# A change to a kernel

A Trainium2 kernel in raw Bass. Each change is traced through the code before it is run; then its result is given, and at the end why.

## The inputs

From the reference program:

~~~python
D_MODEL = 1024
BATCH = 1
SEQ = 256
DEPTH = 1
N_HEADS_A = 8
HEAD_DIM = 64
WIDTH_A = N_HEADS_A * HEAD_DIM
IDX_HEADS = 8
IDX_DIM = 64
TOPK_MAX = 256
N_HEADS_B = 8
WIDTH_B = N_HEADS_B * HEAD_DIM
N_BUCKETS = 32
MAX_DISTANCE = 128
PEER_HEADS = 8
N_KEYS = 128
N_EXPERTS = N_KEYS * N_KEYS
PEER_QDIM = 256
PEER_HALF = PEER_QDIM // 2
PEER_TOPK = 16
Q_BLOCK = 128
TOK_CHUNK = 128
EPS = 1e-6
IN_SPLIT_SIZES = (WIDTH_A, WIDTH_A, WIDTH_A,
                  IDX_HEADS * IDX_DIM, IDX_DIM, IDX_HEADS,
                  WIDTH_B, WIDTH_B, WIDTH_B,
                  D_MODEL, D_MODEL)
IN_WIDTH = 3 * WIDTH_A + IDX_HEADS * IDX_DIM + IDX_DIM + IDX_HEADS + 3 * WIDTH_B + 2 * D_MODEL
MEM_LEN = 256
CONV_CH = D_MODEL // 4
MOBA_WIDTH = D_MODEL // 2
N_MOBA_HEADS = MOBA_WIDTH // HEAD_DIM
GLA_WIDTH = D_MODEL // 4
N_GLA_HEADS = 4
GLA_DV = GLA_WIDTH // N_GLA_HEADS
GLA_DK = GLA_DV // 2
GLA_KEY_WIDTH = N_GLA_HEADS * GLA_DK
GLA_GATE_RANK = 16
GLA_CHUNK = 64
def setup_inputs(seed=0):
    out = dict(first_inputs(seed))
    for name, value in second_inputs(seed + 1).items():
        if name != "x":
            out[name + "_2"] = value
    return out
def setup_inputs(seed=0):
    import zlib
    import numpy as np
    out = dict(_drawn_inputs(seed))
    spreads = {}
    factors = {'b_ada': 3.869,
     'norm1_g': 3.13,
     'norm2_g': 2.907,
     'sc_conv_b_2': 6.102,
     'gla_b_gate_2': 8.0,
     'gla_norm_g_2': 4.015,
     'norm_xattn_g_2': 8.0,
     'norm_mem_g_2': 7.302,
     'ffn_conv_b_2': 23.552,
     'norm_ffn_g_2': 8.0}
    for name, (base, spread) in spreads.items():
        noise = np.random.default_rng([zlib.crc32(name.encode()), seed]).standard_normal(out[name].shape)
        drawn = base * np.exp(spread * noise) if base else spread * noise
        out[name] = __import__('jax').numpy.asarray(drawn.astype(out[name].dtype))
    for name, factor in factors.items():
        out[name] = (out[name] * factor).astype(out[name].dtype)
    return out
~~~

## The kernel

This version passes the check below. Parts that the changes do not touch are left out, as marked.

~~~python
import math
from contextlib import ExitStack
import numpy as np
import concourse.bass as bass
from concourse import mybir
from concourse.alu_op_type import AluOpType as ALU
ACT = mybir.ActivationFunctionType
F32 = mybir.dt.float32
U32 = mybir.dt.uint32
F32R = mybir.dt.float32r
F16 = mybir.dt.float16
AX = mybir.AxisListType.X
T = 256
NC = 2048
UNIT = 1024
NEG = -1.0e30
LOW = -3.0e38
GONE = -3.4e38
EPS = 1e-6
# ... lines 20 to 25 stand in the diff
        self.e = e
        self.met = {}
    def wait_ge(self, sem, v):
        if self.met.get(id(sem), 0) < v:
            self.e.wait_ge(sem, v)
            self.met[id(sem)] = v
class Tally:
    def __init__(self, sem):
        self.sem = sem
# ... lines 35 to 39 left out
class Jobs:
# ... lines 41 to 44 left out
    def step(self, n=3):
# ... lines 46 to 51 left out
def flat(ap):
    return ap.rearrange("p a b -> p (a b)")
def tri3(ap, n):
    return ap.rearrange("p (a b) -> p a b", a=n)
class Plan:
    def __init__(self):
        self.units = []
        self.part = {}
        self.at = {}
    def add(self, name, n, where, kind="split"):
        for _ in range(n):
            j = self.part.get(name, 0)
            self.part[name] = j + 1
            self.at[name, j] = len(self.units)
            self.units.append((name, j, where, kind))
    def slots(self, sets):
        n = len(self.units)
        turn, last, uses = {}, {}, {}
        self.slot, self.use, self.slot_prev = [0] * n, [0] * n, [None] * n
        for i, (_, _, where, _) in enumerate(self.units):
# ... lines 72 to 76 left out
    def buffers(self, ring_of, lead_of, late, free):
        n = len(self.units)
        self.buf, self.buf_prev = [None] * n, [None] * n
        self.hi_no, self.raw_no = [0] * n, [0] * n
        last, at, hi, raw = {}, {}, 0, 0
        order, newest, before = {}, None, ()
        for i, (_, _, _, kind) in enumerate(self.units):
            if kind == "raw":
                raw += 1
                self.raw_no[i] = raw
                continue
            hi += 1
            self.hi_no[i] = hi
            ring = ring_of(i)
            if ring not in order:
                known = sorted((x for x in ring if x in before and x != newest), key=last.get)
                new = [x for x in ring if x not in before]
                order[ring] = ([x for x in new if x in free] + known + [x for x in ring if x == newest]
                               + [x for x in new if x not in free])
                before = ring
            k = at.get(ring, 0)
            at[ring] = k + 1
            b = newest = order[ring][k % len(ring)]
            self.buf[i], self.buf_prev[i] = b, last.get(b)
            last[b] = i
        self.hi_at, self.lo_at = [[] for _ in range(n)], [[] for _ in range(n)]
        m = 0
        for i in range(n):
            while m < n and m <= i + lead_of(i) and (self.buf_prev[m] is None or self.buf_prev[m] < i):
                if self.units[m][3] != "raw":
                    self.hi_at[i].append(m)
                    self.lo_at[late.get(m, min(i + 1, m) if m > i else i)].append(m)
                m += 1
            assert m > i, i
    def lows(self, on_pool):
        self.lo_pool = [k != "raw" and on_pool(i) for i, (_, _, _, k) in enumerate(self.units)]
        self.lo_no = [0] * len(self.units)
        v = g = 0
        for i, (_, _, _, k) in enumerate(self.units):
# ... lines 116 to 123 left out
    def products(self, stages):
# ... lines 125 to 130 left out
        for s in stages:
# ... lines 132 to 157 left out
            else:
                _, name = s
                n += 1
                self.block_no[name, taken[name]] = n
# ... lines 162 to 169 stand in the diff
            P.add(nm, 1, "far")
            P.add("w_ada", 1, "far", "raw")
    P.add("w_pa", 4, "far")
# ... lines 173 to 177 left out
    P.add("w2_mq", 1, "four")
    for nm, k in [("w2_mq", 3), ("w2_mk", 4), ("w2_lr", 1), ("w2_mv", 4), ("w2_gk", 2), ("w2_gv", 2),
                  ("w2_cc", 2), ("w2_ch", 2), ("w2_cb", 2), ("w2_go", 2), ("w2_o", 8), ("w2_xl", 1), ("w2_xq", 2), ("w2_xv", 2), ("w2_xo", 2), ("w_up", 43), ("w_dn", 22)]:
# ... lines 181 to 202 stand in the diff
    P.products(
        [("lin", "w_qi", 4, 8), ("one", "w_ki"), ("lin", "w_qb", 4, 8), ("lin", "w_kb", 4, 8), ("nat", "w_vb", 512),
         ("lin", "w_qa", 4, 8), ("lin", "w_ka", 4, 8), ("nat", "w_va", 512), ("lin", "w_g", 16, 8), ("lin", "w_pb", 8, 4),
# ... lines 206 to 211 left out
EVAC = [("w_qi", 2, "A", 1), ("w_ki", 1, "A", 3), ("w_qb", 2, "A", 1), ("w_kb", 2, "A", 1), ("w_vb", 2, "A", 1),
        ("w_qa", 2, "A", 1), ("w_ka", 2, "A", 1), ("w_va", 2, "A", 1), ("w_g", 8, "A", 1), ("w_pb", 4, "V", 1), ("w_pa", 4, "V", 1),
        ("w_o", 4, "V", 2), ("w_pq", 8, "A", 1), ("u", 64, "A", 1), ("w2_xk", 1, "A", 1), ("fn", 4, "V", 2),
# ... lines 215 to 221 stand in the diff
        ring = RINGS.get(name, (0, 1))
        for p in range(blocks):
# ... lines 224 to 239 left out
def square_row(q, k):
    return ROW[k % 4] if q in (0, 3) or k == 0 else (3, 4, 0)[(k - 1) % 3]
def adds_before(q):
    return sum(ADDS[:q])
def sums_before(q):
    return sum(SUMS[:q])
# ... lines 246 to 266 left out
def build(nc, A, out, scratch, x_kept):
    with ExitStack() as ctx:
        V, S, G, TE, SP = nc.vector, nc.scalar, nc.gpsimd, nc.tensor, nc.sync
        P = stream_plan()
        U = P.units
        EV = evac_counts()
        bank_of, att_bank = block_banks(), attention_banks()
        def sb(name, shape, dt=F32, where=ctx):
            return where.enter_context(nc.sbuf_tensor(name, shape, dt))
        def sem(name):
            return ctx.enter_context(nc.semaphore(name))
        ringb = sb("ringb", [128, 4, UNIT])
        split = sb("split", [128, 3, 2, UNIT], F32R)
        xT = sb("xT", [128, 8, T])
        mod = sb("mod", [128, 48])
        H_all = sb("H", [128, 16 + 16 * T], F32R)
        H = H_all[:, 0:16 * T].rearrange("p (z k t) -> p z k t", z=2, k=8)
        cst = sb("cst", [128, 768])
        vecs = sb("vecs", [128, A["vecs"].shape[1]])
        sm = sb("sm", [128, 160])
        sb("gap6", [128, 16])
        rT = sb("rT", [128, 5, T])
        banks = []
        for i in (0, 1, 2, 3, 4, 6, 7):
            bank = ctx.enter_context(nc.psum_tensor(f"bank{i}", [128, 1024 if i == 4 else 512], F32))
            banks += [bank[:, 0:512], bank[:, 512:1024]] if i == 4 else [bank]
            if i == 4:
                cond_ps = bank[:, :]
        with ExitStack() as ph:
            far = sb("far", [128, 3, UNIT], where=ph)
            PA = sb("PA", [128, 20624], where=ph)
            Yb = sb("Yb", [128, 2, 4, T], F32R, where=ph)
            Ya = sb("Ya", [128, 2, 4, T], F32R, where=ph)
            sb("gap0", [128, 16], where=ph)
            zbuf = sb("zbuf", [128, 2, 3, 384], where=ph)
# ... lines 302 to 307 stand in the diff
        with ExitStack() as ph:
            sb("gap5", [128, 3 * UNIT + 16], where=ph)
            U1_all = sb("U1", [128, 2, 8, T + 64], F32R, where=ph)
        far2 = sb("far2", [128, 6, UNIT])
        with ExitStack() as ph:
            sb("gap1", [128, 16], where=ph)
            Ym = sb("Ym", [128, 2, 8, T], F32R, where=ph)
            MH = sb("MH", [128, 2, 8, T], F32R, where=ph)
# ... lines 316 to 325 left out
        def pieces(t, *sizes):
            at, got = 0, []
# ... lines 328 to 332 left out
        ident, ones, tri_gt = cst[:, 0:128], cst[:, 128:256], cst[:, 256:384]
        up_strict, bd64, iota = cst[:, 384:512], cst[:, 512:640], cst[:, 640:768]
        up2 = up_strict.rearrange("p (o i) -> p o i", o=1).broadcast_to((128, 2, 128))
        qiT, kiT, qaT, kaT, va, qbT, kbT, vb, sg, bm, madd, relw, sc_a = pieces(
# ... lines 337 to 339 left out
        relb, wk = relw[:, 0:2048], relw[:, 2048:2304]
        xs3 = tri3(relb, 8)
# ... lines 342 to 347 stand in the diff
        def diagonals(z):
            return tri3(z, 3)[:, 0:3:2, :]
# ... lines 350 to 362 left out
        skt = PR[:, 80 * 256:80 * 256 + 2048]
        cpn = rT[:, 4, :]
# ... lines 365 to 371 stand in the diff
        t_col = [rt[:, i, :].bitcast(F16).rearrange("p (a i b) -> p a i b", a=2, b=2) for i in range(2)]
        iota2 = rt[:, 2, 0:128].bitcast(F16).rearrange("p (i b) -> p i b", b=2)
# ... lines 374 to 380 left out
        fn, s2 = sc_b[:, 0:2048], sc_b[:, 2048:2304]
        gf2 = tri3(sc_g[:, 0:1024], 8)
        uv = tri3(uT, 2)
        xqT = ctmp
# ... lines 385 to 391 stand in the diff
            return (bufs2 if n >= XL0 else bufs1)[P.buf[n]]
        VO = A["voff"]
        def vec(name, j, n=1):
            o = VO[name] + j
            return vecs[:, o:o + n]
        slot_in = [sem(f"slot_in{i}") for i in range(13)]
        vecs_in, cst_in, x_in, oh_in, rb_in, sk_in, mem_in, bmm_in, wg_in, bg_in, gc_in = (
# ... lines 399 to 404 stand in the diff
            sem(n) for n in ("sq_done", "sq_add", "sq_sum", "rt_done", "nw_done", "r_done", "n_t", "n_hi", "n_lo", "n_keep"))
        sq_pair = sem("sq_pair")
# ... lines 407 to 410 left out
        b_rep, b_mm, b_cp = sem("b_rep"), sem("b_mm"), sem("b_cp")
# ... lines 412 to 424 left out
        g_p, g_a, g_v, g_g = sem("g_p"), sem("g_a"), sem("g_v"), sem("g_g")
        cv_z, cv_c, cv_hi, cv_lo = sem("cv_z"), sem("cv_c"), sem("cv_hi"), sem("cv_lo")
# ... lines 427 to 433 stand in the diff
            return (ev_a if eng == "A" else ev_v, n)
        eps = sm[:, 124:125]
# ... lines 436 to 438 left out
        def recip(q):
            return banks[2][:, T:2 * T] if q == 3 else rT[:, 0, :] if q == 4 else banks[7][:, T:2 * T]
# ... lines 441 to 444 left out
        first_pq = [banks[bank_of["w_pq", c]] for c in (0, 2)]
        shift1 = mod[:, 24:32].rearrange("p (k o) -> p k o", o=1).broadcast_to((128, 8, 2))
# ... lines 447 to 453 stand in the diff
        def bias_m(h, t, W):
            a = 0 if t == 0 else 128
# ... lines 456 to 466 left out
        def tensor_program(t):
            jobs = Jobs()
            freed = [None] * 8
            st = {"pos": 0}
            def mm(o, l, r, start, stop):
                return TE.matmul(o, l, r, start=start, stop=stop, skip_group_check=True)
            def mm3(o, l, r, start, stop):
                mm(o, l[0], r[0], start, False)
                mm(o, l[0], r[1], False, False)
                return mm(o, l[1], r[0], False, stop)
            def claim(b):
                if freed[b]:
                    t.wait_ge(*freed[b])
                return banks[b]
            def unit(name, conc=3):
                while U[st["pos"]][0] == "w_ada":
                    st["pos"] += 1
                n = st["pos"]
                assert U[n][0] == name, (U[n], name)
                st["pos"] += 1
                jobs.step(conc)
                if P.lo_pool[n]:
                    t.wait_ge(lo_g, P.lo_no[n])
                else:
                    t.wait_ge(lo_v, P.lo_no[n])
                return buf(n)
# ... lines 493 to 556 left out
            def one(name, rhs, need, p=0):
                wh, wl = unit(name)
                b = bank_of[name, p]
                claim(b)
                for k in range(8):
                    need(k)
                    last = mm3(banks[b][:, 0:T], (wh[:, k * 128:(k + 1) * 128], wl[:, k * 128:(k + 1) * 128]), rhs(k), k == 0, k == 7)
                last.then_inc(pe_done, 1)
                freed[b] = evac(name, p)
# ... lines 566 to 572 left out
            def sum_up(q, src, first, last):
                mm(banks[7][:, 0:T], ones, src, first, last).then_inc(sq_sum, 1)
# ... lines 575 to 583 left out
            def attend(att, need, need_v=None):
# ... lines 585 to 587 left out
                def scores(p):
# ... lines 589 to 592 left out
                    for i in range(2):
                        for it in two:
                            pair, tt, par = its[it]
                            W = 128 * att["nk"](tt)
# ... lines 597 to 603 left out
                def turned(it):
                    pair, tt, par = its[it]
                    nk = att["nk"](tt)
                    L, _, _ = lane(att, it)
# ... lines 608 to 653 left out
                    turned(it)
                    yield
# ... lines 656 to 665 stand in the diff
                    t.wait_ge(oh_in, 16)
                    t.wait_ge(b_rep, h + 1)
                    mm(o[:, 0:384], ohs[:, 512 + 128 * h:640 + 128 * h], ohs[:, 0:384], True, True).then_inc(b_mm, 1)
                    freed[bias_bank[h]] = (b_cp, h + 1)
            def spread_cond():
                t.wait_ge(c_one, 1)
                t.wait_ge(cond_done, 1)
# ... lines 673 to 696 stand in the diff
                last.then_inc(wi_t, 1)
                freed[b] = (wi_v, 1)
# ... lines 699 to 704 stand in the diff
                        t.wait_ge(*evac("w_ki", 0))
                        for i in range(2):
# ... lines 707 to 1067 left out
        def scalar_program(s):
            jobs = Jobs()
            st = {"pos": 0}
            def splits():
                for m in P.hi_at[st["pos"]]:
                    s.wait_ge(slot_in[P.slot[m]], 16 * P.use[m])
                    if P.buf_prev[m] is not None:
                        s.wait_ge(pe_done, P.unit_no[P.buf_prev[m]])
                    if P.buf[m] == 7:
                        s.wait_ge(c_lo, 128)
                    elif m >= XL0 and P.buf[m] >= 3:
                        s.wait_ge(ev_v, EV["w2_o" if P.buf[m] < 5 else "w2_xo", 3][1])
                    S.copy(buf(m)[0], slots[P.slot[m]]).then_inc(hi_done, 1)
                st["pos"] += 1
            def unit(name, conc=3):
                while U[st["pos"]][0] == "w_ada":
                    splits()
                assert U[st["pos"]][0] == name, (U[st["pos"]], name)
                splits()
                jobs.step(conc)
            def units(name, n, conc=3):
                for _ in range(n):
                    unit(name, conc)
# ... lines 1091 to 1093 left out
            def copy_out(name, p, dst, width=512, rows=128):
                S.copy(dst, take_out(name, p)[0:rows, 0:width]).then_inc(ev_a, 1)
            def lin_copy(name, ncols, dst):
                for p in range(ncols // 2):
                    units(name, 2)
                    copy_out(name, p, dst[:, p * 512:(p + 1) * 512])
# ... lines 1100 to 1105 left out
            def square(q, k, src):
                if k == 0 and q:
                    if q != 5:
# ... lines 1109 to 1118 stand in the diff
                S.activation(square_at(q, k), src, ACT.Square, scale=1.0 / 32).then_inc(sq_done, 1)
            def high(q, j):
                both, n = unscaled(q)
                s.wait_ge(c_half, 4)
                S.activation(both[:, 0, j, :], xT[:, j, :], ACT.Identity, scale=gain_of(q, j)).then_inc(un_hi, 1)
            def squares(q, name):
                def later(c):
# ... lines 1126 to 1131 left out
                    if q == 1:
                        for i in (2 * c, 2 * c + 1):
                            S.activation(U1[:, 0, i, 0:T], xT[:, i, :], ACT.Identity, scale=sm[:, 24 + i:25 + i]).then_inc(q_hi, 1)
# ... lines 1135 to 1161 left out
            def norm(*a, **k):
                for _ in norm_steps(*a, **k):
                    pass
            def attend(att, first_need):
                its = items(att)
                i0 = att["i0"]
                def exps(it):
                    pair, tt, par = its[it]
                    W = 128 * att["nk"](tt)
                    L, _, stt = lane(att, it)
                    if att["bias"]:
                        s.wait_ge(a_mx, i0 + it + 1)
                        src, scale = L[:, :, 0:W], 1.0
                    else:
                        s.wait_ge(a_ng, it + 1)
                        src, scale = tri3(banks[att_bank[i0 + it, "s"]][:, :], 2)[:, :, 0:W], 0.125
                    for i in range(2):
                        S.activation(L[:, i, 0:W], src[:, i, :], ACT.Exp, bias=stt[:, i:i + 1], scale=scale,
                                     accum_out=stt[:, 4 + i:5 + i]).then_inc(a_e, 1)
                def turned(it):
                    pair, tt, par = its[it]
                    W = 128 * att["nk"](tt)
# ... lines 1184 to 1190 left out
                def heads_out(it):
                    if it % 4 == 3:
                        s.wait_ge(a_av, i0 + it + 1)
                        for i in range(2):
                            j = att["y0"] + 2 * (it // 4) + i
                            S.copy(att["Y"][:, 0, j, :], banks[2 + i][:, 0:T]).then_inc(a_yh, 1)
                n = len(its)
                for k in range(n + 4):
# ... lines 1199 to 1205 left out
                        exps(k)
                    if 0 <= k - 3 < n:
# ... lines 1208 to 1245 stand in the diff
                for tt in range(2):
                    W = 128 * (tt + 1)
# ... lines 1248 to 1550 left out
            for c in range(22):
# ... lines 1552 to 1557 left out
                for j in range(2 if c < 21 else 1):
                    i = 2 * c + j
                    S.activation(ftmp[:, c % 4, j * 256:(j + 1) * 256], o[:, j * T:(j + 1) * T], ACT.Identity, bias=vec("f_b", i),
                                 scale=vec("f_w", 88 + i)).then_inc(f_id, 1)
# ... lines 1562 to 1570 left out
        def vector_program(v):
            jobs = Jobs()
            st = {"pos": 0, "low": 0, "ada": 0, "past": 0}
            def lows_until(n):
                while st["low"] < n:
                    for m in P.lo_at[st["low"]]:
                        if not P.lo_pool[m]:
                            hi, lo = buf(m)
                            v.wait_ge(hi_done, P.hi_no[m])
                            V.tensor_tensor(lo, slots[P.slot[m]], hi.bitcast(F32), ALU.subtract).then_inc(lo_v, 1)
                    st["low"] += 1
# ... lines 1582 to 1586 left out
            def mod_part(g):
                c = 8 * PARTS[g - 1]
                v.wait_ge(ada_done, 8 * g)
                v.wait_ge(vecs_in, 16)
                V.tensor_tensor(mod[:, c:c + 8], made[:, 8 * g - 8:8 * g], vec("b_ada", c, 8), ALU.add).then_inc(mod_done, 1)
            def ada_add(n):
                a = st["ada"]
                st["ada"] += 1
                w = slots[P.slot[n]]
# ... lines 1596 to 1604 stand in the diff
                if st["past"] >= 24 and st["past"] % 8 == 0:
                    mod_part(st["past"] // 8)
                lows()
                if st["ada"] == st["past"]:
                    ada_add(n)
                st["past"] += 1
            def unit(name, conc=3, ahead=False):
                while U[st["pos"]][0] == "w_ada":
                    ada_unit()
                assert U[st["pos"]][0] == name, (U[st["pos"]], name)
                lows()
                if st["pos"] < len(U) and U[st["pos"]][0] == "w_ada":
                    ada_add(st["pos"])
                if ahead:
                    lows_ahead()
                jobs.step(conc)
            def units(name, n, conc=3):
                for _ in range(n):
                    unit(name, conc)
# ... lines 1624 to 1637 left out
            def norm_steps(i, src, gain, shift=None):
                both = MH if i == 2 else H
# ... lines 1640 to 1653 left out
            def norm(*a, **k):
                for _ in norm_steps(*a, **k):
                    pass
# ... lines 1657 to 1674 left out
            def attend(att, first_need):
                its = items(att)
                i0, l0 = att["i0"], att["l0"]
                def soft(it):
                    pair, tt, par = its[it]
                    W = 128 * att["nk"](tt)
                    L, _, stt = lane(att, it)
                    L = L[:, :, 0:W]
# ... lines 1683 to 1690 left out
                        V.scalar_tensor_tensor(out=L, in0=o, scalar=0.125, in1=att["bias"](4 * pair + par, tt, W),
                                               op0=ALU.mult, op1=ALU.add).then_inc(a_l, 1)
# ... lines 1693 to 1698 left out
                def weigh(it):
                    pair, tt, par = its[it]
                    W = 128 * att["nk"](tt)
# ... lines 1702 to 1713 left out
                            V.tensor_tensor(att["Y"][:, 1, j, :], banks[2 + i][:, 0:T], att["Y"][:, 0, j, :].bitcast(F32), ALU.subtract).then_inc(a_yl, 1)
# ... lines 1715 to 1725 left out
                for k in range(n + 4):
                    if k + 1 < n:
                        soft(k + 1)
                    if k < n:
                        weigh(k)
# ... lines 1731 to 1740 stand in the diff
            v.wait_ge(vecs_in, 16)
            gains = vecs[:, VO["norm1_g"]:VO["final_norm_g"] + 8]
            V.tensor_scalar(gains, gains, -0.5, None, ALU.mult).then_inc(c_half, 1)
            V.tensor_scalar(vec("gla_norm_g", 0), vec("gla_norm_g", 0), -0.5, None, ALU.mult).then_inc(c_half, 1)
            v.wait_ge(c_half, 2)
            V.scalar_tensor_tensor(out=g4, in0=vec("final_g", 0, 8), scalar=4.0, in1=vec("final_g", 0, 8), op0=ALU.mult, op1=ALU.mult).then_inc(c_half, 1)
# ... lines 1747 to 1770 stand in the diff
                v.wait_ge(wi_t, 1)
                V.tensor_scalar(tri3(sm[:, 48:64], 2), tri3(banks[3][:, 0:256], 2)[:, :, 64:72], (64 ** -0.5) * (8 ** -0.5), None, ALU.mult).then_inc(wi_v, 1)
                for tt in range(2):
                    W = 128 * (tt + 1)
# ... lines 1775 to 1857 left out
            for c in range(4):
# ... lines 1859 to 1861 left out
                v.wait_ge(*evac("w_g", 4 + c))
# ... lines 1863 to 1867 left out
            for c in range(4):
# ... lines 1869 to 1871 left out
                V.tensor_tensor(g, o[:, :], g, ALU.mult).then_inc(ev_v, 1)
                v.wait_ge(*evac("w_pa", c))
# ... lines 1874 to 1880 stand in the diff
            v.wait_ge(mod_prep, 4)
            def low1(tiles):
                for j in tiles:
                    v.wait_ge(q_hi, j + 2)
                    V.scalar_tensor_tensor(out=U1[:, 1, j, 0:T], in0=xT[:, j, :], scalar=sm[:, 24 + j:25 + j], in1=U1[:, 0, j, 0:T].bitcast(F32),
                                           op0=ALU.mult, op1=ALU.subtract).then_inc(q_lo, 1)
            for c in range(4):
                units("w_o", 2)
                if c == 0:
                    v.wait_ge(q_hi, 1)
                    V.tensor_tensor(U1[:, 1, :, T:T + 2], shift1, U1[:, 0, :, T:T + 2].bitcast(F32), ALU.subtract).then_inc(q_lo, 1)
# ... lines 1892 to 2117 left out
                V.tensor_tensor(tri3(mqT[:, p * 512:(p + 1) * 512], 2), tri3(take_out("w2_mq", p), 2),
                                s2.rearrange("p (a t) -> p a t", a=1).broadcast_to((128, 2, T)), ALU.mult).then_inc(ev_v, 1)
# ... lines 2120 to 2306 left out
        def gpsimd_program(g):
            jobs = Jobs()
            st = {"pos": 0}
            def units(n):
                for _ in range(n):
                    for m in P.lo_at[st["pos"]]:
                        if P.lo_pool[m]:
                            hi, lo = buf(m)
                            g.wait_ge(hi_done, P.hi_no[m])
                            G.tensor_tensor(lo, slots[P.slot[m]], hi.bitcast(F32), ALU.subtract).then_inc(lo_g, 1)
                    st["pos"] += 1
                    jobs.step()
            def all_units(name):
                units(P.part[name])
            def add_steps(q):
                acc = squares_sum
                for k in range(1, ADDS[q] + 1):
# ... lines 2324 to 2326 left out
                    G.tensor_tensor(acc, acc if k > 1 else rT[:, square_row(q, 0), :], rT[:, square_row(q, k), :], ALU.add).then_inc(sq_add, 1)
                    yield
# ... lines 2329 to 2341 stand in the diff
            g.wait_ge(skew_out, 16 * 8)
            for h in range(8):
                fl = scratch[h].rearrange("p n -> (p n)")
                src = fl[127:127 + 128 * 383].rearrange("(p n) -> p n", n=383)
                G.dma_start(bm3[:, h, 128:384], src[:, 0:256]).then_inc(skew_in, 16)
            for tt in range(2):
                W = 128 * (tt + 1)
# ... lines 2349 to 2456 left out
def constants():
    p = np.arange(128)
    f = np.float32
    cst = np.concatenate([
        np.eye(128), np.ones((128, 128)), (p[:, None] > p[None, :]), (p[None, :] > p[:, None]),
        (p[:, None] // 64 == p[None, :] // 64), np.broadcast_to(p[None, :], (128, 128))], 1).astype(f)
    oh = np.zeros((32, 384), f)
# ... lines 2464 to 2480 left out
def tiles(w, kt, per):
# ... lines 2482 to 2484 left out
def rows(w, width):
    kk = NC // width
    a = w.reshape(8 // kk, kk, 128, width).transpose(0, 2, 1, 3)
    return np.ascontiguousarray(a.reshape(8 // kk, 128, NC))
# ... lines 2489 to 2501 stand in the diff
    A["w_ki"] = tiles(pad(np.concatenate([part[4], part[5]], 1), 128), 8, 1)
    A["w_va"], A["w_vb"] = rows(part[2], 512), rows(part[8], 512)
    A["w_qb"], A["w_kb"] = tiles(part[6], 8, 2), tiles(part[7], 8, 2)
    A["w_g"] = tiles(np.concatenate([part[9], part[10]], 1), 8, 2)
    A["w_pa"], A["w_pb"] = tiles(f["w_proj_a"][0], 4, 4), tiles(f["w_proj_b"][0], 4, 4)
    A["w_o"] = tiles(f["w_out"][0], 8, 2)
    A["w_pq"] = tiles(f["peer_wq"][0], 8, 2)
# ... lines 2509 to 2516 left out
    A["w2_mq"], A["w2_mk"], A["w2_mv"] = tiles(p2[3], 8, 2), tiles(p2[4], 8, 2), rows(p2[5], 512)
# ... lines 2518 to 2523 left out
    A["w2_xk"], A["w2_xl"], A["w2_xv"] = tiles(kv[:, 0:128], 8, 1), tiles(kv[:, 128:256], 8, 1), rows(kv[:, 256:512], 256)
    A["w2_xo"] = tiles(f["xattn_wo_2"][0], 2, 8)
    def ag(a):
        x, y = a[:, :2752], a[:, 2752:]
        both = np.concatenate([x[:, :2688].reshape(-1, 21, 1, 128), y[:, :2688].reshape(-1, 21, 1, 128)], 2).reshape(-1, 5376)
        return pad(np.concatenate([both, x[:, 2688:], y[:, 2688:]], 1), 5632)
    A["w_up"] = tiles(ag(f["ffn_w_up_2"][0]), 8, 2)
# ... lines 2531 to 2557 left out
    A, feeds = {}, {}
    for name, a in arrays.items():
        A[name] = nc.dram_tensor(f"in_{name}", a.shape, mybir.dt.from_np(a.dtype), kind="ExternalInput").ap()
# ... lines 2561 to 2569 left out
~~~

## The check

Each version is built for the chip and then run in the instruction-level simulator with its race detector on. The run must end, and the outputs must be finite and agree with the reference within bounds. A version can fail by a data race, a semaphore race, a deadlock, NaN or inf, wrong values, a read of memory that it has not written, or a refusal by the build. The simulator fills memory that was never written with NaN and refuses most reads of bytes that still belong to an earlier tile.

## Change 1, to the kernel above

~~~diff
--- before.py
+++ after.py
@@ -20,6 +20,9 @@
 UP16 = 32768.0
 DOWN16 = 1.0 / 32768.0
 PARTS = (1, 0, 2, 3, 4, 5)
+START = ["w_ada", "w_ada", "w_qi"] * 4 + ["w_ada"] * 4 + ["w_ki"] + ["w_ada"] * 4
+FIRST = [((0, 1, 2), (0, 1)), "table", ((0, 1, 2), (2,)), "table", ((3,), (0, 1, 2)), "table", ((0, 1, 2, 3), (3,)), "table",
+         ((4,), (0, 1, 2, 3)), "table", ((5,), (0, 1, 2, 3)), ((0, 1, 2, 3, 4, 5), (4,)), "table", ((6,), range(5)), ((7,), range(5))]
 UNSCALED_UP = 2
 class Port:
     def __init__(self, e):
@@ -162,8 +165,9 @@
                 unit_end(name)
 def stream_plan():
     P = Plan()
-    P.add("w_ada", 16, "far", "raw")
-    for nm, k in [("w_qi", 4), ("w_ki", 1), ("w_qb", 4), ("w_kb", 4), ("w_vb", 4)]:
+    for nm in START:
+        P.add(nm, 1, "far", "raw" if nm == "w_ada" else "split")
+    for nm, k in [("w_qb", 4), ("w_kb", 4), ("w_vb", 4)]:
         P.add(nm, k, "far")
     for nm, k in [("w_qa", 4), ("w_ka", 4), ("w_va", 4), ("w_g", 16), ("w_pb", 4)]:
         for _ in range(k):
@@ -181,22 +185,23 @@
         P.add(nm, k, "far2")
     P.slots({"far": range(7), "four": range(4), "far2": list(range(7, 13)) + list(range(4))})
     QA0 = P.at["w_qa", 0]
-    PQ0, U0, PA0, UP0, QI0 = P.at["w_pq", 0], P.at["u", 0], P.at["w_pa", 0], P.at["w_up", 0], P.at["w_qi", 0]
+    PQ0, U0, PA0, UP0, QB0 = P.at["w_pq", 0], P.at["u", 0], P.at["w_pa", 0], P.at["w_up", 0], P.at["w_qb", 0]
     XK0 = P.at["w2_xk", 0]
     XL0 = P.at["w2_xl", 0]
+    ring_start = (0, 1, 2, 3, 8, 9, 10)
     ring4, ring3, ring3x, ring6, ring7 = tuple(range(4)), tuple(range(3)), (0, 1, 2, 7), (0, 1, 2, 7, 3, 4), (0, 1, 2, 7, 3, 4, 5)
     def ring_of(i):
-        return ring7 if i >= UP0 else ring6 if i >= XL0 else ring3x if i >= XK0 else ring3 if i >= PQ0 + 4 else ring4
+        return ring7 if i >= UP0 else ring6 if i >= XL0 else ring3x if i >= XK0 else ring3 if i >= PQ0 + 4 else ring4 if i >= QB0 + 2 else ring_start
     def lead_of(i):
-        return 0 if i < QI0 - 1 else 4 if QA0 - 2 <= i < PA0 else 3 if i < PQ0 + 3 else 2 if i < XK0 - 2 else 3 if i < XL0 else 4 if i < XL0 + 2 else 5 if i < UP0 else 6
-    P.buffers(ring_of, lead_of, {QI0 + 2: QI0 + 1}, (7,))
+        return 0 if i < QB0 - 2 else 2 if i == QB0 - 2 else 4 if QA0 - 2 <= i < PA0 else 3 if i < PQ0 + 3 else 2 if i < XK0 - 2 else 3 if i < XL0 else 4 if i < XL0 + 2 else 5 if i < UP0 else 6
+    P.buffers(ring_of, lead_of, {}, (7,))
     first = [P.at["w_pq", j] for j in range(4)] + [P.at["w2_xq", j] for j in range(2)] + list(range(UP0, UP0 + 4))
     O0, DN6 = P.at["w2_o", 0], P.at["w_dn", 6]
     busy = [P.at["v", 92], P.at["v", 95], UP0 + 4]
     def on_pool(i):
         if i in first or i in busy or O0 <= i < UP0 or i >= DN6:
             return False
-        if QI0 <= i < QI0 + 2:
+        if i < QB0:
             return True
         return i >= UP0 and i % 3 == 0
     P.lows(on_pool)
@@ -215,7 +220,7 @@
         ("w2_mq", 2, "V", 1), ("w2_mk", 2, "A", 1), ("w2_lr", 1, "A", 1), ("w2_mv", 2, "A", 1), ("w2_gk", 1, "A", 1), ("w2_gv", 2, "A", 1),
         ("w2_cc", 1, "A", 1), ("w2_ch", 1, "V", 1), ("w2_cb", 1, "V", 1), ("w2_go", 1, "A", 1), ("w2_o", 4, "V", 2), ("w2_xl", 1, "A", 1), ("w2_xq", 2, "V", 1), ("w2_xv", 1, "A", 1),
         ("w2_xo", 4, "V", 2), ("w_dn", 4, "V", 2)]
-RINGS = {"w_pq": (4, 5, 6), "u": (4, 5, 6, 7), "w2_xk": (6,), "w2_xl": (4, 5), "w2_xv": (2,), "fn": (4, 5, 0, 1), "w2_mq": (4, 5), "w_vb": (2, 3), "w2_mv": (2, 3), "w_up": (0, 1, 2, 3), "w_dn": (4, 5)}
+RINGS = {"w_ki": (2,), "w_pq": (4, 5, 6), "u": (4, 5, 6, 7), "w2_xk": (6,), "w2_xl": (4, 5), "w2_xv": (2,), "fn": (4, 5, 0, 1), "w2_mq": (4, 5), "w_vb": (2, 3), "w2_mv": (2, 3), "w_up": (0, 1, 2, 3), "w_dn": (4, 5)}
 def block_banks():
     out, n = {}, 0
     for name, blocks in [e[:2] for e in EVAC] + [("w_up", 22)]:
@@ -302,6 +307,9 @@
             split1 = sb("split1", [128, 1, 2, UNIT], F32R, where=ph)
             cond = sb("cond", [128, 2 * UNIT], where=ph)
         with ExitStack() as ph:
+            sb("gap7", [128, 3 * UNIT + 1312], where=ph)
+            split6 = sb("split6", [128, 2, UNIT], F32R, where=ph)
+        with ExitStack() as ph:
             PR = sb("PR", [128, 128 * 256], where=ph)
             cpw = sb("cpw", [128, 640], where=ph)
             rt = sb("rt", [128, 3, 256], where=ph)
@@ -342,6 +350,7 @@
         ohs = sc_a[0:32, :]
         cond_row, ones_row = sc_a[0:1, 1536:2560], sc_a[0:1, 2560:2688]
         cond_all, made = cond[:, 0:UNIT], cond[:, UNIT:UNIT + 48]
+        ones_first, scaled_x = bm[:, 0:256], banks[6][:, 0:T]
         zs = [flat(zbuf[:, i, :, :]) for i in range(2)] + [relw[:, 0:1152], relw[:, 1152:2304]]
         zs = [[z[:, i * 384:(i + 1) * 384] for i in range(3)] for z in zs]
         U1 = U1_all[:, :, :, 0:T + 2]
@@ -365,7 +374,7 @@
         xTf = flat(xT[:, :, :])
         cp2, cpa = tri3(cpw[:, 0:256].bitcast(U32), 2), cpw[:, 256:384].bitcast(U32)
         gp = tri3(cpw[:, 0:512].bitcast(F16), 4)
-        tb = [z.bitcast(F16) for z in (flat(rT[:, 0:4, :]), xTf[:, 0:1024], xTf[:, 1024:2048])]
+        tb = [z.bitcast(F16) for z in (flat(rT[:, 0:4, :]), xTf[:, 32:1056], xTf[:, 1056:2048])]
         io16 = tb[0][:, 0:2048]
         t_row = [z[:, 0:512].rearrange("p (a i b) -> p a i b", a=2, b=2) for z in tb]
         t_gate = [z[:, 512:1536].rearrange("p (z a i b) -> p z a i b", z=2, a=2, b=2) for z in tb]
@@ -385,7 +394,8 @@
         slots = [ringb[:, i, :] for i in range(4)] + [far[:, i, :] for i in range(3)] + [far2[:, i, :] for i in range(6)]
         bufs = [(split[:, i, 0, :], split[:, i, 1, :]) for i in range(3)]
         last_buf = [(split5[:, 0, :], split5[:, 1, :])]
-        bufs1 = bufs + [(split1[:, 0, 0, :], split1[:, 0, 1, :])] + 3 * [None] + last_buf
+        bufs1 = bufs + [(split1[:, 0, 0, :], split1[:, 0, 1, :])] + 3 * [None] + last_buf + [
+            (flat(Y[:, 0, :, :]), flat(Y[:, 1, :, :])) for Y in (Yb, Ya)] + [(split6[:, 0, :], split6[:, 1, :])]
         bufs2 = bufs + [(split4[:, i, 0, :], split4[:, i, 1, :]) for i in range(4)] + last_buf
         XL0 = P.at["w2_xl", 0]
         def buf(n):
@@ -399,6 +409,7 @@
             sem(n) for n in ("vecs_in", "cst_in", "x_in", "oh_in", "rb_in", "sk_in", "mem_in", "bmm_in", "wg_in", "bg_in", "gc_in"))
         skew_out, skew_in, y_out = sem("skew_out"), sem("skew_in"), sem("y_out")
         hi_done, lo_v, lo_g, pe_done, ev_a, ev_v = (sem(n) for n in ("hi_done", "lo_v", "lo_g", "pe_done", "ev_a", "ev_v"))
+        one_done, m_sc, m_sh = sem("one_done"), sem("m_sc"), sem("m_sh")
         c_in, c_one, cond_done, cond_mm, cond_cp = (sem(n) for n in ("c_in", "c_one", "cond_done", "cond_mm", "cond_cp"))
         ada_done, mod_done, mod_prep = (sem(n) for n in ("ada_done", "mod_done", "mod_prep"))
         sq_done, sq_add, sq_sum, rt_done, nw_done, r_done, n_t, n_hi, n_lo, n_keep = (
@@ -427,7 +438,7 @@
         f_g = sem("f_g")
         f_id, f_t1, f_t2, f_e, f_x, f_hi, f_lo = (sem(n) for n in ("f_id", "f_t1", "f_t2", "f_e", "f_x", "f_hi", "f_lo"))
         cum_bank = ((6, 7, 4, 5), (6, 7, 2, 3))
-        bias_bank = (0, 1, 2, 3, 6, 0, 1, 2)
+        bias_bank = 8 * (3,)
         index_bank = (6, 7, 4, 5)
         def evac(name, p):
             eng, n = EV[name, p]
@@ -447,7 +458,7 @@
         squares_sum = rT[:, 2, :]
         sq3 = tri3(fn, 8)
         def square_at(q, k):
-            return sq3[:, k - 4, :] if q == 3 and k >= 4 else rT[:, square_row(q, k), :]
+            return xs3[:, k, :] if q == 0 else sq3[:, k - 4, :] if q == 3 and k >= 4 else rT[:, square_row(q, k), :]
         def bias_a(h, t, W):
             a = 0 if t == 0 else 128
             return bm3[:, h:h + 3:2, a:a + W]
@@ -656,10 +667,8 @@
                 for p in range(n // 2):
                     values(p)
             def keep_busy(n):
-                t.wait_ge(cst_in, 16)
-                o = claim(3)
                 for _ in range(n):
-                    mm(o[:, 0:T], ident, cst[:, 0:T], True, True)
+                    mm(banks[7][:, 0:T], ones_first[:, 0:128], ones_first, True, True)
             def bias_tables(heads):
                 for h in heads:
                     o = claim(bias_bank[h])
@@ -673,24 +682,42 @@
                 for i in range(2):
                     last = mm(banks[4 + i][:, :], ones_row, cond_row[:, i * 512:(i + 1) * 512], True, True)
                 last.then_inc(cond_mm, 1)
+            t.wait_ge(one_done, 1)
+            keep_busy(7)
             spread_cond()
-            bias_tables(range(8))
-            claim(7)
-            t.wait_ge(cst_in, 16)
+            keep_busy(3)
+            bias_tables((0, 1))
+            keep_busy(3)
             for k in range(8):
                 t.wait_ge(sq_done, k + 1)
-                sum_up(0, rT[:, square_row(0, k), :], k == 0, k == 7)
-            freed[7] = (n_t, 8)
-            keep_busy(10)
-            t.wait_ge(cond_cp, 2)
-            freed[4] = freed[5] = (ada_done, 16)
+                mm(banks[7][:, 0:T], ones_first[:, 0:128], xs3[:, k, :], k == 0, k == 7).then_inc(sq_sum, 1)
             mh = normed(0)
-            lin("w_qi", 4, hk, mh, both=True)
-            one("w_ki", hk, mh)
+            first = [n for n, u in enumerate(U[0:len(START)]) if u[0] != "w_ada"]
+            place = [(banks[bank_of["w_qi", j // 2]], j % 2) if j < 4 else (banks[bank_of["w_ki", 0]], 0) for j in range(5)]
+            tables = iter(range(2, 8))
+            for step in FIRST:
+                if step == "table":
+                    bias_tables((next(tables),))
+                    continue
+                for k in step[0]:
+                    mh(k)
+                    for j in step[1]:
+                        n, (o, half) = first[j], place[j]
+                        t.wait_ge(lo_g, P.lo_no[n])
+                        wh, wl = buf(n)
+                        last = mm3(o[:, half * T:(half + 1) * T], (wh[:, k * 128:(k + 1) * 128], wl[:, k * 128:(k + 1) * 128]), hk(k),
+                                   k == 0 and half == 0, k == 7)
+                        if k == 7:
+                            last.then_inc(pe_done, 1)
+            st["pos"] = len(START)
+            for b, by in ((bank_of["w_qi", 0], evac("w_qi", 0)), (bank_of["w_qi", 1], evac("w_qi", 1)), (bank_of["w_ki", 0], evac("w_ki", 0)),
+                          (4, (ada_done, 16)), (5, (ada_done, 16)), (6, (n_lo, 8)), (7, (n_t, 8))):
+                freed[b] = by
             def index_steps():
                 yield
                 b = 3
                 claim(b)
+                t.wait_ge(cst_in, 16)
                 t.wait_ge(*evac("w_ki", 0))
                 for tt in range(2):
                     last = TE.transpose(banks[b][:, 128 * tt:128 * tt + 128], wk[:, 128 * tt:128 * tt + 128], ident)
@@ -699,6 +726,8 @@
                 for tt in range(2):
                     W = 128 * (tt + 1)
                     for g in range(2):
+                        if g:
+                            t.wait_ge(cond_cp, 2)
                         for par in range(2):
                             claim(index_bank[2 * g + par])
                         t.wait_ge(*evac("w_qi", 1))
@@ -1109,10 +1138,8 @@
                         root_table()
                     s.wait_ge(sq_sum, sums_before(q))
                     s.wait_ge(n_lo, 8 * scaled_before(q))
-                if k >= 4:
-                    if q == 0:
-                        s.wait_ge(sq_sum, sums_before(q) + k - 3)
-                    elif q == 3:
+                if k >= 4 and q:
+                    if q == 3:
                         s.wait_ge(fn_t, 4)
                     else:
                         s.wait_ge(sq_add, adds_before(q) + k - 3)
@@ -1208,38 +1235,76 @@
                         heads_out(k - 3)
                     yield
             S.dma_start(cond_row, A["c_row"]).then_inc(c_in, 16)
+            S.dma_start(ohs[:, 384:392], A["rel_bias"]).then_inc(rb_in, 16)
+            S.dma_start(ohs[:, 0:384], A["oh"]).then_inc(oh_in, 16)
             S.dma_start(vecs[:, :], A["vecs"]).then_inc(vecs_in, 16)
-            S.dma_start(ohs[:, 0:384], A["oh"]).then_inc(oh_in, 16)
-            S.dma_start(ohs[:, 384:392], A["rel_bias"]).then_inc(rb_in, 16)
+            S.dma_start(xT[:, :, :], A["xT"]).then_inc(x_in, 16)
             s.wait_ge(c_in, 16)
             S.activation(cond_row, cond_row, ACT.Silu).then_inc(cond_done, 1)
-            s.wait_ge(slot_in[P.slot[3]], 16 * P.use[3])
-            S.dma_start(cst[:, :], A["cst"]).then_inc(cst_in, 16)
-            S.dma_start(xT[:, :, :], A["xT"]).then_inc(x_in, 16)
             s.wait_ge(c_eps, 1)
             S.activation(sm[:, 125:126], eps, ACT.Abs_reciprocal_sqrt)
             def bias_tables(heads):
                 for h in heads:
                     s.wait_ge(b_mm, h + 1)
                     S.copy(sg[:, 384 * h:384 * h + 384], banks[bias_bank[h]][:, 0:384]).then_inc(b_cp, 1)
-            bias_tables(range(8))
+            def high_of(n):
+                while st["pos"] <= n:
+                    splits()
+            def scale(k):
+                s.wait_ge(ada_done, 2 * k + 1)
+                s.wait_ge(mod_prep, 2)
+                S.activation(sm[:, 24 + k:25 + k], made[:, 2 * k:2 * k + 1], ACT.Identity, bias=sm[:, 32 + k:33 + k], scale=vec("norm1_g", k)).then_inc(m_sc, 1)
+            def shifted(k):
+                s.wait_ge(ada_done, 2 * k + 2)
+                S.activation(mod[:, k:k + 1], made[:, 2 * k + 1:2 * k + 2], ACT.Identity, bias=vec("b_ada", k)).then_inc(m_sh, 1)
+                s.wait_ge(n_t, k + 1)
+                s.wait_ge(m_sh, k + 1)
+                S.activation(H[:, 0, k, :], scaled_x, ACT.Identity, bias=mod[:, k:k + 1]).then_inc(n_hi, 1)
+            w_first = [P.at["w_qi", j] for j in range(4)] + [P.at["w_ki", 0]]
+            bias_tables((0,))
             s.wait_ge(x_in, 16)
             for k in range(8):
                 square(0, k, xT[:, k, :])
+            bias_tables((1,))
+            high_of(w_first[0])
+            for k in range(3):
+                scale(k)
             root(0)
-            for _ in range(16):
-                splits()
-            s.wait_ge(mod_done, 2)
-            norm(0, shift=lambda j: mod[:, j:j + 1])
-            s.wait_ge(cond_mm, 1)
-            for i in range(2):
-                S.copy(cond_all[:, i * 512:(i + 1) * 512], banks[4 + i][:, :]).then_inc(cond_cp, 1)
-            lin_copy("w_qi", 4, qiT)
-            unit("w_ki")
+            high_of(w_first[1])
+            shifted(0)
+            shifted(1)
+            high_of(w_first[2])
+            shifted(2)
+            bias_tables((2,))
+            scale(3)
+            shifted(3)
+            bias_tables((3,))
+            high_of(w_first[3])
+            bias_tables((4,))
+            scale(4)
+            shifted(4)
+            bias_tables((5,))
+            scale(5)
+            shifted(5)
+            bias_tables((6,))
+            high_of(w_first[4])
+            scale(6)
+            shifted(6)
+            S.dma_start(cst[:, :], A["cst"]).then_inc(cst_in, 16)
+            scale(7)
+            high_of(len(START) - 2)
+            shifted(7)
+            bias_tables((7,))
+            high_of(len(START) - 1)
+            for p in range(2):
+                copy_out("w_qi", p, qiT[:, p * 512:(p + 1) * 512])
             o = take_out("w_ki", 0)
             S.copy(wk, o[:, 0:T]).then_inc(ev_a, 1)
             for par in range(2):
                 S.copy(kiT[64 * par:64 * par + 64, :], o[0:64, 0:T]).then_inc(ev_a, 1)
+            s.wait_ge(ada_done, 16)
+            for i in range(2):
+                S.copy(cond_all[:, i * 512:(i + 1) * 512], banks[4 + i][:, :]).then_inc(cond_cp, 1)
             def index_steps():
                 yield
                 q = 0
@@ -1596,9 +1661,11 @@
                 v.wait_ge(slot_in[P.slot[n]], 16 * P.use[n])
                 if a < 16:
                     v.wait_ge(cond_mm, 1)
+                    row = cond_ps
                 else:
                     v.wait_ge(cond_cp, 2)
-                V.scalar_tensor_tensor(out=w, in0=w, scalar=1.0, in1=cond_ps if a < 16 else cond_all, op0=ALU.mult, op1=ALU.mult,
+                    row = cond_all
+                V.scalar_tensor_tensor(out=w, in0=w, scalar=1.0, in1=row, op0=ALU.mult, op1=ALU.mult,
                                        accum_out=made[:, a:a + 1]).then_inc(ada_done, 1)
             def ada_unit():
                 n = st["pos"]
@@ -1731,10 +1798,6 @@
                     if 0 <= k - 3 < n:
                         heads_out(k - 3)
                     yield
-            def scaled(tiles):
-                for j in tiles:
-                    V.scalar_tensor_tensor(out=xs3[:, j, :], in0=xT[:, j, :], scalar=sm[:, 24 + j:25 + j], in1=recip(0),
-                                           op0=ALU.mult, op1=ALU.mult).then_inc(n_t, 1)
             V.memset(ones_row, 1.0).then_inc(c_one, 1)
             V.memset(eps, EPS).then_inc(c_eps, 1)
             V.memset(eps2, EPS * EPS).then_inc(c_eps, 1)
@@ -1747,24 +1810,46 @@
             V.scalar_tensor_tensor(out=gfm, in0=vec("final_g", 0, 8), scalar=-2.0, in1=vec("norm_mix_g", 0, 8), op0=ALU.mult, op1=ALU.mult).then_inc(c_half, 1)
             b1 = vec("b_ada", 8, 8)
             V.tensor_scalar(b1, b1, 1.0, None, ALU.add).then_inc(mod_prep, 1)
-            for _ in range(16):
-                ada_unit()
+            raw = [n for n, u in enumerate(U) if u[0] == "w_ada"]
+            def ada(k, z):
+                ada_add(raw[2 * k + z])
+            v.wait_ge(mod_prep, 1)
+            V.tensor_tensor(sm[:, 32:40], b1, vec("norm1_g", 0, 8), ALU.mult).then_inc(mod_prep, 1)
+            def scaled(k):
+                v.wait_ge(m_sc, k + 1)
+                if k:
+                    v.wait_ge(n_lo, k)
+                V.scalar_tensor_tensor(out=scaled_x, in0=xT[:, k, :], scalar=sm[:, 24 + k:25 + k], in1=recip(0),
+                                       op0=ALU.mult, op1=ALU.mult).then_inc(n_t, 1)
+            def low_of(k):
+                v.wait_ge(n_hi, k + 1)
+                v.wait_ge(m_sh, k + 1)
+                V.scalar_tensor_tensor(out=H[:, 1, k, :], in0=scaled_x, scalar=mod[:, k:k + 1],
+                                       in1=H[:, 0, k, :].bitcast(F32), op0=ALU.add, op1=ALU.subtract).then_inc(n_lo, 1)
+            for k in (0, 1):
+                ada(k, 0)
+                ada(k, 1)
+            ada(2, 0)
+            v.wait_ge(x_in, 16)
             root(0)
-            v.wait_ge(mod_prep, 1)
-            V.tensor_tensor(made[:, 0:8], made[:, 0:8], b1, ALU.add).then_inc(mod_prep, 1)
-            mod_part(2)
-            v.wait_ge(mod_prep, 2)
-            V.tensor_tensor(sm[:, 24:32], made[:, 0:8], vec("norm1_g", 0, 8), ALU.mult).then_inc(mod_done, 1)
-            v.wait_ge(mod_done, 2)
-            for j in range(10):
-                if j < 8:
-                    scaled((j,))
-                if j >= 2:
-                    v.wait_ge(n_hi, j - 1)
-                    V.scalar_tensor_tensor(out=H[:, 1, j - 2, :], in0=xs3[:, j - 2, :], scalar=mod[:, j - 2:j - 1],
-                                           in1=H[:, 0, j - 2, :].bitcast(F32), op0=ALU.add, op1=ALU.subtract).then_inc(n_lo, 1)
-            units("w_qi", 4)
-            unit("w_ki")
+            scaled(0)
+            ada(2, 1)
+            low_of(0)
+            scaled(1)
+            low_of(1)
+            scaled(2)
+            low_of(2)
+            for k in range(3, 8):
+                ada(k, 0)
+                if k in (5, 7):
+                    low_of(k - 1)
+                scaled(k)
+                ada(k, 1)
+                if k not in (4, 6):
+                    low_of(k)
+            st["past"] = 16
+            st["pos"] = len(START)
+            lows_until(len(START))
             xc = Tally(x_c)
             def index_steps():
                 yield
@@ -1874,7 +1959,7 @@
                 V.tensor_tensor(g, g, gb, ALU.add).then_inc(mg_sum, 1)
                 v.wait_ge(mg_hi, c + 1)
                 V.tensor_tensor(flat(H[:, 1, 2 * c:2 * c + 2, :]), g, flat(H[:, 0, 2 * c:2 * c + 2, :]).bitcast(F32), ALU.subtract).then_inc(mg_lo, 1)
-            v.wait_ge(mod_done, 5)
+            v.wait_ge(mod_done, 3)
             V.tensor_scalar(sm[:, 32:40], mod[:, 32:40], 1.0, None, ALU.add).then_inc(mod_prep, 1)
             v.wait_ge(mod_prep, 3)
             V.tensor_tensor(sm[:, 24:32], sm[:, 32:40], vec("norm2_g", 0, 8), ALU.mult).then_inc(mod_prep, 1)
@@ -2329,13 +2414,13 @@
             def adds(q):
                 for _ in add_steps(q):
                     pass
+            G.memset(ones_first, 1.0).then_inc(one_done, 1)
             g.wait_ge(rb_in, 16)
             for h in range(8):
                 G.tensor_copy(ohs[:, 512 + 128 * h:640 + 128 * h], ohs[:, 384 + h:385 + h].broadcast_to((32, 128))).then_inc(b_rep, 1)
-            st["pos"] = P.at["w_qi", 0]
-            units(1)
-            fourth = P.at["w_qi", 3]
-            g.wait_ge(slot_in[P.slot[fourth]], 16 * P.use[fourth])
+            units(len(START))
+            seventh = P.at["w_qb", 1]
+            g.wait_ge(slot_in[P.slot[seventh]], 16 * P.use[seventh])
             for h in range(8):
                 g.wait_ge(b_cp, h + 1)
                 G.dma_start(scratch[h], sg[:, 384 * h:384 * h + 384]).then_inc(skew_out, 16)
@@ -2489,13 +2574,14 @@
 def cols(v):
     v = v.reshape(-1)
     return v.reshape(-1, 128).T
+BLOCKS = [8 * z + k for k in range(8) for z in range(2)] + list(range(16, 48))
 def lay_out(i):
     f = {k: np.asarray(v) for k, v in i.items()}
     A = {}
     w = f["w_in"][0]
     o = np.cumsum([0, 512, 512, 512, 512, 64, 8, 512, 512, 512, 1024, 1024])
     part = [w[:, o[n]:o[n + 1]] for n in range(11)]
-    A["w_ada"] = np.ascontiguousarray(f["w_ada"][0].T.reshape(6, 8, 128, 1024)[list(PARTS)].reshape(48, 128, 1024))
+    A["w_ada"] = np.ascontiguousarray(f["w_ada"][0].T.reshape(6, 8, 128, 1024)[list(PARTS)].reshape(48, 128, 1024)[BLOCKS])
     A["c_row"] = np.ascontiguousarray(f["c"].reshape(1, 1024))
     A["w_qa"], A["w_ka"], A["w_qi"] = tiles(part[0], 8, 2), tiles(part[1], 8, 2), tiles(part[3], 8, 2)
     pad = lambda a, n: np.concatenate([a, np.zeros((a.shape[0], n - a.shape[1]), a.dtype)], 1)
~~~

### Trace

1. Hunks in order.
- START lists 21 units (16 `w_ada`, 4 `w_qi`, 1 `w_ki`); FIRST is the PE order.
- `stream_plan`: units are interleaved, QB0 = 21, `ring_start` = (0,1,2,3,8,9,10), a new `lead_of`, and lows below QB0 go to Pool.
- RINGS: `w_ki` goes to bank 2.
- `split6` is overlaid on PA. `ones_first` is `bm[:, 0:256]`; `scaled_x` is bank 6.
- `tb` views move by 32 columns. `bufs1` gains Yb, Ya and `split6`.
- Semaphores `one_done`, `m_sc`, `m_sh` are added; `bias_bank` is all 3; `square_at(0,k)` is `xs3`.
- PE, ACT, DVE and Pool prologues are rewritten; `mod_done` 5 becomes 3; BLOCKS permutes `w_ada`.

2. Plan. Positions: qi at 2, 5, 8, 11; ki at 16; raw at 0,1,3,4,6,7,9,10,12-15,17-20. The first ring gives qi0..qi3 bufs 0-3, ki buf 8 (Yb), qb0 buf 9 (Ya), qb1 buf 10 (`split6`). `bufs1` has 3 + 1 + 3 None + 1 = 8 entries before Yb, so 8, 9, 10 are right. At unit 23 ring4 starts; bufs 0-3 are known and sorted by last use, so qb2 takes buf 0 with predecessor unit 2. `lead_of` gives 0 up to 18, 2 at 19, 3 at 20. So `hi_at[19]` holds 21 and `hi_at[20]` holds 22 and 23. `lo_at[20]` holds 21, and `lows_until(21)` covers it on DVE. The assertion `m > i` holds.

3. Does `split6` trample live PA data? It starts at 3072 + 1312 = 4384 floats from the base that `far` shares; PA starts at 3072, so it covers PA[1312:3360]. `qiT` is 1024 wide and `kiT` 256, if unpadded ending at 1280, below 1312. The next pieces, `qaT` and `kaT`, are written after the later `w_qa` products, which follow `w_qb` in PE order. The piece sizes are left out, so the exact edge is not printed. Yb and Ya are filled by attention only after later PE work.

4. Block layout: BLOCKS index 2k+z is 8z+k, and PARTS puts scale first. So `made[:, 2k]` is scale k and `made[:, 2k+1]` is shift k. `scale(k)` computes made*g + (b+1)*g from `sm[:, 32+k]`, guarded by `mod_prep` 2; g already carries -0.5, since DVE waits `c_half` 2 first. The algebra equals the old product. From raw 16 on the order is unchanged.

5. PSUM accumulation. qi0 and qi1 share a bank: `k == 0 and half == 0` sets start only for half 0. At k=0 qi0 comes first and clears the bits of the whole bank; qi1 then overwrites in its own columns, which the Trainium skill's PSUM page allows for disjoint columns. For bank 1, qi2 starts in step 3 of FIRST and qi3's k=0 comes two entries later with its bits still clear. Nothing else writes banks 0, 1, 2 in between, as bias tables now use bank 3. Every j receives k = 0..7 once; `pe_done` fires for j = 0..4 in the order of the units.

6. Deadlock by hand, start. Pool: memset, eight `b_rep`, then lows. PE: `one_done`, `spread_cond`, table 0; table 1 claims bank 3 on `b_cp` 1, which ACT gives before its squares. PE then consumes squares 1..8. DVE does raw 0,1,3,4,6 (all in the first seven slots, if slots rotate), so `ada_done` is 5 and ACT's `scale(0..2)` (needing 1, 3, 5) passes before root. `scaled(0)` needs `m_sc` 1; `ada(2,1)` uses unit 7, whose slot follows unit 0.

7. Middle. ACT's `bias_tables((2,))` needs `b_mm` 3, which PE issues after k = 0..2 of qi0 and qi1: `n_lo` 3 and `lo_g` 2. Both come without any later ACT work, as `shifted(2)` and `high_of(w_first[1])` precede. DVE k=3 takes unit 9, whose slot was unit 2, freed by `lo_g` 1. `scaled(3)` waits `m_sc` 4, given after table 2. At k=4 DVE skips `low_of(4)`, takes `ada(5,0)`, then waits `n_hi` 5 from `shifted(4)`, which needs `ada_done` 10 and `n_t` 5. `scaled(5)` needs `n_lo` 5, just issued. No cycle.

8. End. `scale(6)` needs `ada_done` 13, from unit 17 in unit 10's slot. `ada(6,1)` is unit 18 in unit 11's slot, freed by `lo_g` 4, whose high came at `high_of(w_first[3])`. `high_of(19)` needs unit 21 loaded, in unit 14's slot, released at raw 11. Table 7 needs `n_lo` 6 and `lo_g` 5, both earlier. `high_of(20)` waits for qi0's `pe_done`, which needs `n_lo` 8; `shifted(7)` precedes it. Unit 23 takes ki's slot, freed by `lo_g` 5. All close. The SP program is left out.

9. Bank 6: does DVE overwrite `scaled_x` under a reader? `scaled(k)` waits `n_lo` k, and `low_of` waits `n_hi`, so ACT's read is over. Bank 7: keep-busy matmuls and sums precede `sq_sum` 8; afterwards only readers of `recip` touch it until `freed[7] = (n_t, 8)`. Banks 4 and 5: ACT copies after `ada_done` 16; PE's index group g=1 waits `cond_cp` 2. Bank 6 is released by `n_lo` 8. Operands: `scaled` and `low_of` each have one PSUM tensor input, and the output of `scaled` in PSUM is fp32, which is legal.

10. `ones_first` lies in `bm`, later the target of skew DMAs. Those wait `skew_out` 128, hence `b_cp` 8, hence table 7, which PE runs after every matmul reading it. `xs3` in `relw` is read by PE before root; `wk` is columns 2048 up, disjoint. Eight separate `xs3` rows justify dropping the `sq_sum` wait.

11. Counts. `mod_done` lost two increments (`mod_part(2)` and the gain product), so 5 becomes 3 after groups 3, 4, 5. `mod_prep` still reaches 2 before the later 3 and 4. `n_t`, `n_hi`, `n_lo` stay at 8, `sq_sum` at 8. `past` = 16 and `ada` = 16 agree. A further `mod_done` wait in left-out lines would need the same shift; none is printed.

12. `cst` now loads late, and PE's early `cst_in` wait is gone; PE waits again in `index_steps` before `ident`. Does Pool or DVE read masks without its own wait? DVE's first printed index step waits `wi_t`, whose matmul follows `cst_in`. Pool's readers after `skew_in` are left out.

13. `scaled(0)` reads `recip(0)` soon after `root(0)`. Whether `root` waits on its own last write is in left-out lines; the old code had `mod_done` waits in between. Likewise `tb[2]` now has 1984 halves; printed slices end at 1536.

14. Forecast: no printed line fails. The riskiest new access is the single-bank `scaled_x`, closed by `v.wait_ge(n_lo, k)` with `v.wait_ge(n_hi, k + 1)`. The remainder of risk is a hidden consumer of `cst`, `recip` or `mod_done`, most likely a race. A pass is expected.

Verdict before the run: it passes the check (chance of passing: 73 in 100).

### Result

The version passed the check.

## Why change 1 passed

A near version failed with a data race:

~~~text
PsumBankConflict: PSUM bank conflict (core 0): DVE WRITE(bank3) and the earlier PE WRITE(bank3) both use PSUM bank 3, partitions 0-31, and nothing orders them: the earlier instruction is PE instruction #13 and engine DVE is only synchronized with PE instructions through #9.
Prior Instruction I-1048 :  PE Matmult wait:S[b_rep]>=1 out=[dt.float32@bank3_set:[[512, 128], [1, 384]]] in=[dt.float32@PA_set+17280:[[20624, 32], [1, 384]], dt.float32@PA_set+17792:[[20624, 32], [1, 128]]] start_tensor_calc=True stop_tensor_calc=True tile_size=(32, 128) tile_position=(0, 0)  update:S[b_mm]++1
[cut]
~~~

From that version to this one (the hunks that bear on the fault; 4 others are left out):

~~~diff
--- before.py
+++ after.py
@@ -351,6 +351,5 @@
         cond_row, ones_row = sc_a[0:1, 1536:2560], sc_a[0:1, 2560:2688]
         cond_all, made = cond[:, 0:UNIT], cond[:, UNIT:UNIT + 48]
-        made_first, ones_first = banks[3][:, 448:464], bm[:, 0:256]
-        scaled_x = [banks[6][:, i * T:(i + 1) * T] for i in range(2)]
+        ones_first, scaled_x = bm[:, 0:256], banks[6][:, 0:T]
         zs = [flat(zbuf[:, i, :, :]) for i in range(2)] + [relw[:, 0:1152], relw[:, 1152:2304]]
         zs = [[z[:, i * 384:(i + 1) * 384] for i in range(3)] for z in zs]
@@ -1251,12 +1251,14 @@
                 while st["pos"] <= n:
                     splits()
-            def shifted(tiles):
-                for k in tiles:
-                    s.wait_ge(ada_done, 2 * k + 2)
-                    s.wait_ge(vecs_in, 16)
-                    S.activation(mod[:, k:k + 1], made_first[:, 2 * k + 1:2 * k + 2], ACT.Identity, bias=vec("b_ada", k)).then_inc(m_sh, 1)
-                    s.wait_ge(n_t, k + 1)
-                    s.wait_ge(m_sh, k + 1)
-                    S.activation(H[:, 0, k, :], scaled_x[k % 2], ACT.Identity, bias=mod[:, k:k + 1]).then_inc(n_hi, 1)
+            def scale(k):
+                s.wait_ge(ada_done, 2 * k + 1)
+                s.wait_ge(mod_prep, 2)
+                S.activation(sm[:, 24 + k:25 + k], made[:, 2 * k:2 * k + 1], ACT.Identity, bias=sm[:, 32 + k:33 + k], scale=vec("norm1_g", k)).then_inc(m_sc, 1)
+            def shifted(k):
+                s.wait_ge(ada_done, 2 * k + 2)
+                S.activation(mod[:, k:k + 1], made[:, 2 * k + 1:2 * k + 2], ACT.Identity, bias=vec("b_ada", k)).then_inc(m_sh, 1)
+                s.wait_ge(n_t, k + 1)
+                s.wait_ge(m_sh, k + 1)
+                S.activation(H[:, 0, k, :], scaled_x, ACT.Identity, bias=mod[:, k:k + 1]).then_inc(n_hi, 1)
             w_first = [P.at["w_qi", j] for j in range(4)] + [P.at["w_ki", 0]]
             bias_tables((0,))
@@ -1652,10 +1662,10 @@
                 if a < 16:
                     v.wait_ge(cond_mm, 1)
-                    row, to = cond_ps, made_first
+                    row = cond_ps
                 else:
                     v.wait_ge(cond_cp, 2)
-                    row, to = cond_all, made
+                    row = cond_all
                 V.scalar_tensor_tensor(out=w, in0=w, scalar=1.0, in1=row, op0=ALU.mult, op1=ALU.mult,
-                                       accum_out=to[:, a:a + 1]).then_inc(ada_done, 1)
+                                       accum_out=made[:, a:a + 1]).then_inc(ada_done, 1)
             def ada_unit():
                 n = st["pos"]
@@ -1804,39 +1814,32 @@
             def ada(k, z):
                 ada_add(raw[2 * k + z])
-            def scale(k):
-                v.wait_ge(ada_done, 2 * k + 1)
-                v.wait_ge(mod_prep, 1)
-                V.tensor_scalar(sm[:, 24 + k:25 + k], made_first[:, 2 * k:2 * k + 1], b1[:, k:k + 1], vec("norm1_g", k), ALU.add, ALU.mult).then_inc(m_sc, 1)
+            v.wait_ge(mod_prep, 1)
+            V.tensor_tensor(sm[:, 32:40], b1, vec("norm1_g", 0, 8), ALU.mult).then_inc(mod_prep, 1)
             def scaled(k):
                 v.wait_ge(m_sc, k + 1)
-                if k >= 2:
-                    v.wait_ge(n_lo, k - 1)
-                V.scalar_tensor_tensor(out=scaled_x[k % 2], in0=xT[:, k, :], scalar=sm[:, 24 + k:25 + k], in1=recip(0),
+                if k:
+                    v.wait_ge(n_lo, k)
+                V.scalar_tensor_tensor(out=scaled_x, in0=xT[:, k, :], scalar=sm[:, 24 + k:25 + k], in1=recip(0),
                                        op0=ALU.mult, op1=ALU.mult).then_inc(n_t, 1)
             def low_of(k):
                 v.wait_ge(n_hi, k + 1)
                 v.wait_ge(m_sh, k + 1)
-                V.scalar_tensor_tensor(out=H[:, 1, k, :], in0=scaled_x[k % 2], scalar=mod[:, k:k + 1],
+                V.scalar_tensor_tensor(out=H[:, 1, k, :], in0=scaled_x, scalar=mod[:, k:k + 1],
                                        in1=H[:, 0, k, :].bitcast(F32), op0=ALU.add, op1=ALU.subtract).then_inc(n_lo, 1)
-            ada(0, 0)
-            ada(0, 1)
-            scale(0)
-            ada(1, 0)
-            ada(1, 1)
-            scale(1)
+            for k in (0, 1):
+                ada(k, 0)
+                ada(k, 1)
             ada(2, 0)
             v.wait_ge(x_in, 16)
             root(0)
             scaled(0)
-            scaled(1)
-            scale(2)
             ada(2, 1)
             low_of(0)
+            scaled(1)
+            low_of(1)
             scaled(2)
-            low_of(1)
             low_of(2)
             for k in range(3, 8):
                 ada(k, 0)
-                scale(k)
                 if k in (5, 7):
                     low_of(k - 1)
~~~

The easiest break is bank 3. `bias_bank = 8 * (3,)` sends all eight bias tables through it while DVE runs the early `ada` products. This version keeps DVE out: `accum_out=made[:, a:a + 1]`, and `made` is `cond[:, UNIT:UNIT + 48]`, columns 1024 to 1071 of an SBUF tensor. Bank 3 then has only PE writes and ACT copies, paired by `b_mm` and `b_cp`, until the index steps.

The near version used `to = made_first`, that is `banks[3][:, 448:464]`. The tables write columns 0 to 383, so no byte was shared; the bank was. The PE count fits: seven keep-busy matmuls, two condition matmuls (through #9, the reach of `v.wait_ge(cond_mm, 1)`), three more keep-busy, and table 0 as #13, with its `b_rep` >= 1 wait. The DVE write is likely the first `ada` accumulation, since the message does not print that instruction.

The rule is in the message and in the Trainium skill's PSUM page: two engines on one bank and quadrant collide even at disjoint columns, so the accesses must be ordered. With `made` in SBUF no DVE write is left in that window.

On a chip. No chip run of this version is shown, and a pass in the simulator leaves that open.

The trace in hindsight. The forecast was right. No single step decided it. Step 5 mentions bank 3 only for PE, and step 9 goes through banks 4, 5, 6 and 7; that DVE's accumulations stay out of bank 3 was never closed, and step 14 named `scaled_x` as riskiest. False: step 5, "two entries later": in FIRST, qi2 starts at index 2 and qi3 at index 6, four entries later (two without the tables); the bits are still clear. Also too narrow: step 9, "only readers of `recip`": `recip(0)` is `banks[7][:, T:2 * T]`, while the PE matmuls there write only columns 0 to T - 1, so another engine must also write bank 7 after the sums, in the left-out `root`. Steps 3, 8, 12 and 13 leaned on left-out lines (piece sizes, SP program, `cst` readers, `root`). The pass settles their doubts for the simulator: no race, deadlock or wrong value appeared.

To carry over. When matmuls are moved into one PSUM bank beside early work of another engine, list every engine that touches that bank, accumulator outputs included, whatever the columns, and find the wait for each pair.
